# A change to a kernel

A Trainium2 kernel in raw Bass. Each change is traced through the code before it is run; then its result is given, and at the end why.

## The inputs

From the reference program:

~~~python
D_MODEL = 1024
BATCH = 1
SEQ = 256
DEPTH = 2
PLE_DIM = 256
DIFF_HEADS = 8
DIFF_HEAD_DIM = 64
DIFF_V_DIM = 2 * DIFF_HEAD_DIM
MLA_HEADS = 8
MLA_Q_RANK = 384
MLA_KV_RANK = 256
MLA_NOPE_DIM = 64
MLA_ROPE_DIM = 32
MLA_V_DIM = 64
ROPE_THETA = 10000.0
REL_BUCKETS = 32
REL_MAX_DIST = 128
DENSE_FF = 2816
N_EXPERTS = 8
TOP_K = 2
EXPERT_FF = 3584
EXPERT_BLOCK = 128
Q_BLOCK = 128
EPS = 1e-5
DEEPNORM_ALPHA = (2.0 * DEPTH) ** 0.25
DEEPNORM_BETA = (8.0 * DEPTH) ** -0.25
N_DENSE = (DEPTH + 1) // 2
N_MOE = DEPTH // 2
DIFF_Q_COLS = DIFF_HEADS * 2 * DIFF_HEAD_DIM
DIFF_K_COLS = DIFF_HEADS * 2 * DIFF_HEAD_DIM
DIFF_V_COLS = DIFF_HEADS * DIFF_V_DIM
GATE_COLS = 2 * D_MODEL
IN_SIZES = (DIFF_Q_COLS, DIFF_K_COLS, DIFF_V_COLS, MLA_Q_RANK, MLA_KV_RANK, MLA_ROPE_DIM, GATE_COLS)
IN_SPLIT_IDX = [sum(IN_SIZES[:j + 1]) for j in range(len(IN_SIZES) - 1)]
IN_COLS = sum(IN_SIZES)
GRID_W = 64
EPS_2 = 1e-6
A_HEADS = 8
A_KV_HEADS = 2
A_HEAD_DIM = 64
A_BLOCK = 128
def setup_inputs(seed=0):
    out = dict(first_inputs(seed))
    for name, value in second_inputs(seed + 1).items():
        if name != "x":
            out[name + "_2"] = value
    return out
def setup_inputs(seed=0):
    import zlib
    import numpy as np
    out = dict(_drawn_inputs(seed))
    spreads = {}
    factors = {'b_gate': 4.847,
     'diff_subln_g': 3.43,
     'mla_q_norm_g': 4.995,
     'mla_kv_norm_g': 7.088,
     'q_norm_g_2': 8.0,
     'k_norm_g_2': 8.0}
    for name, (base, spread) in spreads.items():
        noise = np.random.default_rng([zlib.crc32(name.encode()), seed]).standard_normal(out[name].shape)
        drawn = base * np.exp(spread * noise) if base else spread * noise
        out[name] = jnp.asarray(drawn.astype(out[name].dtype))
    for name, factor in factors.items():
        out[name] = (out[name] * factor).astype(out[name].dtype)
    return out
~~~

## The kernel

This version passes the check below. Parts that the changes do not touch are left out, as marked.

~~~python
import math
from contextlib import ExitStack
from dataclasses import dataclass
import concourse.bass as bass
from concourse import mybir
from concourse.alu_op_type import AluOpType as ALU
F32 = mybir.dt.float32
F32R = mybir.dt.float32r
I32 = mybir.dt.int32
I16 = mybir.dt.int16
ACT = mybir.ActivationFunctionType
AX = mybir.AxisListType
ALPHA = 4.0 ** 0.25
NEG = -1.0e30
NRAW = 5
# ... lines 16 to 36 left out
    def up(self, name, *keys, by=1):
        if name not in self.sems:
            self.sems[name] = self.new(name)
        self.n[name] = self.n.get(name, 0) + by
        for key in keys:
            self.found[key] = (self.sems[name], self.n[name])
        return self.sems[name], by
    def at(self, *key):
        if self.known is None:
            return None, 0
        return self.known[key]
    def counted(self):
        self.known, self.found, self.n = self.found, {}, {}
class Memory:
    def __init__(self, nc, ctx):
        self.nc, self.serial = nc, 0
        t = lambda name, shape, dt=F32, c=ctx, side=None: self.new(name, shape, dt, c, side)
        hl = lambda name, shape, c, side=None: (self.new(name + "h", shape, F32R, c, side),
                                                self.new(name + "l", shape, F32R, c, side))
        self.ps = [ctx.enter_context(nc.psum_tensor(f"ps{i}", [128, 1024], F32)) for i in range(4)]
# ... lines 57 to 61 left out
        self.ident = t("ident", [128, 128])
# ... lines 63 to 142 left out
    def second(self, t, hl, c):
        with ExitStack() as c0:
            self.gn, self.hrm = t("gn", [128, 1024], F32, c0), t("hrm", [128, 2, 1024], F32, c0)
        with ExitStack() as c0:
            self.gm, self.odn = t("gm", [128, 4, 2, 512], F32, c0), t("odn", [128, 2, 8, 64], F32, c0)
            with ExitStack() as c1:
                self.bd = t("bd", [128, 2, 32], F32, c1)
                self.qkv = t("qkv", [128, 3, 2, 512], F32, c1)
                self.mk, self.ng = t("mk", [128, 16, 64], F32, c1), t("ng", [128, 64], F32, c1)
                with ExitStack() as c2:
                    self.grid(t, hl, c2)
                with ExitStack() as c2:
                    self.delta(t, c2)
            self.md, self.obT3 = t("md", [128, 2, 1024], F32, c0), hl("obT2", [128, 4, 256], c0)
            self.mT2 = hl("mT2", [128, 8, 256], c0)
        self.hT2 = hl("hT2", [128, 22, 256], c)
        self.cwf = t("cwf", [128, 44, 3], F32, c)
        self.ci = [t(f"ci{k}", [128, 4, 258], F32, c) for k in range(2)]
        self.co = [t(f"co{k}", [128, 4, 256], F32, c) for k in range(2)]
# ... lines 162 to 187 stand in the diff
class Gemm:
    def __init__(self, stage, x, W, form, kt, n0, w, needs=()):
        self.stage, self.x, self.form, self.kt, self.n0, self.w, self.needs = stage, x, form, kt, n0, w, needs
        if form == "b":
# ... lines 192 to 194 left out
class Plan:
# ... lines 196 to 204 left out
        for step in self.order:
# ... lines 206 to 212 left out
    def mixer(self, i):
        a, m = self.a, self.m
        W = a["w_in"][i]
        xt = [("xT", "x0", 4)] if i == 0 else [("xT", "f0", 1)]
        job = []
        for nm, n0 in (("q", 0), ("k", 1024)):
            for cb in range(2):
                job += self.gemm((nm, i, cb), "qkv", m.xT, W, "b", 8, n0 + 512 * cb, 512, xt)
        for cb in range(2):
# ... lines 222 to 237 left out
        for hp in range(4):
# ... lines 239 to 253 left out
        job = []
        for cb in range(4):
            job += self.gemm(("g", i, cb), "gate", m.xT, W, "a", 8, 3744 + 512 * cb, 512, xt)
        for cb in range(2):
# ... lines 258 to 267 left out
        for cb in range(2):
# ... lines 269 to 271 left out
        for cb in range(2):
# ... lines 273 to 287 left out
        for cb in range(2):
# ... lines 289 to 318 left out
    def mixer2(self, l):
        a, m, o = self.a, self.m, self.order
        W = a["w_in_2"][l]
        o += [("rms", f"n{l}")]
        xt = [("xT", f"n{l}", 1)]
        din = []
        for j in range(3):
            din.append(self.gemm(("dc", l, j), "conv", m.xT, W, "b", 8, 768 + 512 * j, 512, xt))
        z = self.gemm(("z", l), "conv", m.xT, W, "a", 8, 2336, 512, xt)
        bd = self.gemm(("bd2", l), "conv", m.xT, W, "a", 8, 2304, 32, xt)
# ... lines 329 to 350 stand in the diff
        for cb in range(2):
            o += self.gemm(("wo2", l, cb), "merge2", m.mT2, a["w_out_2"][l], "a", 8, 512 * cb, 512,
                           [("mdT", l, 0), ("mdT", l, 1)])
    def delta(self, l, fill):
        o = self.order
        o += [("dd", l)]
        for t in range(2):
            o += [("kq", l, t), ("de", l, t, 0), ("de", l, t, 1), ("gram", l, t)]
        o += fill[0:1]
        for t in range(2):
            o += [("qkT", l, t, 0), ("qkT", l, t, 1)]
        o += fill[1:2]
# ... lines 363 to 370 stand in the diff
                    o += [("s1", l, 0, d, k - 1) for d in range(2)]
                o += [("lu", k) + c for c in K]
# ... lines 373 to 383 stand in the diff
        xt = [("xT", f"f2{l}", 1)]
        for cb in range(6):
            for k in range(2):
                o += self.gemm(("up", l, cb, k), "ffn2", m.xT, a["w_up_2"][l], "b", 8, 2816 * k + 512 * cb,
                               min(512, 2816 - 512 * cb), xt)
        o += [("fend", l)]
        for cb in range(2):
# ... lines 391 to 394 left out
        self.at = k.counts.at
        self.prev, self.next_unit, self.tiles = None, 0, 2
    def up(self, name, *keys):
        sem, by = self.c.up(name, *keys)
        self.prev = (sem, self.c.n[name])
        return sem, by
    def psum(self, *key):
        return self.m.ps[self.p.slot[key]]
# ... lines 403 to 439 left out
        self.prev, self.next_unit = state
class Tensor(Engine):
# ... lines 442 to 449 left out
    def fill(self, key, *free):
        while self.n % 4 in self.open:
            self.n += 1
        s = self.n % 4
        self.n += 1
        for f in self.free[s]:
            self.e.wait_ge(*self.at(*f))
        self.free[s] = free
        self.p.slot[key] = s
        return self.m.ps[s]
    def do(self, step):
        what, a = step[0], step[1:]
        if what == "u":
            self.unit(*a)
        elif what == "embed":
            self.e.wait_ge(*self.at("ld", "ident"))
            self.e.wait_ge(*self.at("ld", "x"))
# ... lines 467 to 505 left out
        elif what == "pT":
            self.e.wait_ge(*self.at("ld", "pf", a[0]))
# ... lines 508 to 519 left out
            for t in range(2):
                self.e.wait_ge(*self.at("rms", a[0], t))
                self.tile("ln", self.m.hrm, a[0], t)
        elif what == "ctr":
# ... lines 524 to 532 stand in the diff
            self.turn_scores("grid", self.m.sg_, ("gt",) + a, ("gexp",) + a, a[1] % 2, 4)
        elif what == "gp":
            self.grid_values(*a)
        elif what == "obT2":
            self.e.wait_ge(*self.at("ob2", a[0], 3))
            self.turned("grid", self.m.ob2, ("obT2",) + a, 0, 4)
        elif what in ("dd", "de", "kq", "gram", "qkT", "t0", "lq", "lu", "du", "s1", "s2"):
            self.delta(what, *a)
        elif what == "odT":
            self.e.wait_ge(*self.at("odn", a[0]))
            self.turned("merge2", self.m.odn[:, :, :, :].rearrange("p t h n -> p t (h n)"), ("odT",) + a, 0, 4)
# ... lines 544 to 557 left out
        ps = self.psum(*g)
# ... lines 559 to 585 left out
        ps = self.fill(key, key)
# ... lines 587 to 593 left out
        ps = self.fill(("xT", tag, t), ("xT", tag, t))
# ... lines 595 to 597 left out
    def heads(self, stage, src, key, h0, hc, dk):
        ps = self.fill(key, key)
        for h in range(hc):
            for t in range(2):
                ins = self.e.transpose(ps[0:dk, (h * 2 + t) * 128:(h * 2 + t + 1) * 128], src[:, t, h0 + h, 0:dk],
                                       self.m.ident[:, :])
        ins.then_inc(*self.up("turned_" + stage, ("full",) + key))
    def mla_scores(self, i, hp):
        e, m = self.e, self.m
        if hp == 0:
            for nm in ("hTq", "hTk"):
                for h0 in (0, 4):
                    e.wait_ge(*self.at(nm, i, h0))
        ps = self.fill(("ms", i, hp), ("ms", i, hp))
        for q in range(2):
            h = 2 * hp + q
            for part, o, n in PARTS:
                qo = 128 - 128 * part
                ins = e.matmul(ps[:, q * 512 + o:q * 512 + o + n], m.qTm[:, h, qo:qo + 128], m.kTm[:, h, 0:n],
                               start=True, stop=True)
        ins.then_inc(*self.up("mm_mla", ("full", "ms", i, hp)))
    def turn_scores(self, stage, s, key, ready, b, nb):
        self.e.wait_ge(*self.at(*ready))
        ps = self.fill(key, key)
# ... lines 622 to 626 left out
    def mla_values(self, i, hp):
        e, m, b = self.e, self.m, hp % 2
        ps = self.fill(("mp", i, hp), ("ob", i, hp))
        e.wait_ge(*self.at("mt", i, hp))
# ... lines 631 to 636 left out
        ins.then_inc(*self.up("mm_mla", ("full", "mp", i, hp)))
# ... lines 638 to 643 left out
        ps = self.fill(("ds", i, h), ("ds", i, h))
        for qo, o, n in ((128, 0, 256), (0, 256, 128)):
# ... lines 646 to 652 left out
        ps = self.fill(("dv", i, h), ("oa", i, h))
# ... lines 654 to 660 left out
        ps = self.psum("dv", i, h)
# ... lines 662 to 665 left out
        ins = e.matmul(ps[:, 512:640], m.wT[:, b, 256:384], v(0), start=True, stop=True)
        ins.then_inc(*self.up("mm_diff", ("full", "dv", i, h)))
        self.open.discard(self.p.slot["dv", i, h])
    def route(self):
        e, m = self.e, self.m
        ps = self.fill(("pos",), ("cnt",))
        e.wait_ge(*self.at("mask"))
        e.wait_ge(*self.at("ld", "tri"))
# ... lines 674 to 677 left out
        ins = e.matmul(ps[0:1, 16:24], m.tri[:, 1, 0:1], m.mask[:, 1, :], start=False, stop=True)
# ... lines 679 to 696 left out
        ps = self.fill(("turn", ex), ("selgT", ex))
# ... lines 698 to 704 left out
        ps = self.fill(("ac", ex, cb), ("hTe", ex, cb))
# ... lines 706 to 713 left out
        ps = self.fill(("sc", ex, cb), ("y", ex, cb))
# ... lines 715 to 721 left out
    def conv_turn(self, l, j):
        e, m = self.e, self.m
        key = ("ctr", l, j)
        ps = self.fill(key, key)
        e.wait_ge(*self.at("cv", l, j))
        for q in range(2):
            for k in range(4):
# ... lines 729 to 744 stand in the diff
        e, m, b = self.e, self.m, hp % 2
        ps = self.fill(("gp", l, hp), ("ob2", l, hp))
        e.wait_ge(*self.at("gt", l, hp))
        for q in range(2):
            vh = (2 * hp + q) // 4
            o = lambda t: ps[:, q * 512 + t * 64:q * 512 + t * 64 + 64]
            for t, k0 in ((1, 0), (0, 2)):
                e.matmul(o(t), m.pT2[:, b, q, k0 * 128:k0 * 128 + 128], m.va[:, 0, vh, :], start=True, stop=False)
                ins = e.matmul(o(t), m.pT2[:, b, q, k0 * 128 + 128:k0 * 128 + 256], m.va[:, 1, vh, :], start=False,
                               stop=True)
        ins.then_inc(*self.up("mm_grid", ("full", "gp", l, hp)))
    def delta(self, what, *a):
        if what in ("dd", "de", "kq", "gram", "qkT"):
            self.delta_front(what, *a)
        elif what == "s1" or what == "s2":
            self.delta_scan(what, *a)
        else:
            self.delta_inverse(what, *a)
    def delta_front(self, what, l, t=0, d=0):
        e, m = self.e, self.m
        key = (what, l, t, d) if what in ("de", "qkT") else (what, l, t) if what != "dd" else (what, l)
        if what == "dd":
            e.wait_ge(*self.at("ld", "mk", l))
# ... lines 768 to 796 left out
        elif what == "gram":
# ... lines 798 to 800 left out
            for j in range(2):
                for r_ in range(4):
                    for c in range(2):
                        for a_ in range(2):
                            hp, s = slice(64 * a_, 64 * a_ + 64), slice(64 * c, 64 * c + 64)
# ... lines 806 to 819 left out
    def delta_inverse(self, what, *a):
# ... lines 821 to 823 left out
        W, Q, R = m.W[d], m.Q[d], m.R[d]
# ... lines 825 to 860 left out
    def delta_scan(self, what, l, step, d, n):
# ... lines 862 to 864 left out
        S = m.S[d][(2 * step + n) % 2]
        before = (l, step, d, 0) if n else (l, 0, d, 1)
# ... lines 867 to 878 left out
        ps = self.fill(("s2",) + K4, ("od",) + K4)
# ... lines 880 to 882 left out
        ins.then_inc(*self.up("mm_delta", ("full", "s2") + K4))
# ... lines 884 to 890 left out
        ps = self.fill(key, free)
# ... lines 892 to 895 left out
def bands(ps, n=2):
    return ps[:, :].rearrange("p (t n) -> p t n", t=n)
def halves(x_):
    return x_.rearrange("p (r a n) -> p a r n", r=4, a=2)
class Scalar(Engine):
# ... lines 901 to 908 left out
    def high(self, stage, key, src, dst):
        self.e.wait_ge(*self.at("full", *key))
        self.e.activation(dst, src, ACT.Copy).then_inc(*self.up("hi_" + stage, ("hiT",) + key))
    def root(self, key):
        n = {"cq": (0, 2), "ck": (2, 4), "ln": (0, 2), "rms": (0, 2), "dn": (0, 16), "gn8": (0, 8), "gn2": (0, 2),
             "qk0": (0, 16), "qk1": (16, 32), "out": (0, 16)}[key[0]]
        r = self.m.rs[:, n[0]:n[1]]
        self.e.wait_ge(*self.at("rs", *key))
        self.e.activation(r, r, ACT.Sqrt).then_inc(*self.up("a_root", ("sqrt",) + key))
    def do(self, step):
        e, m, what, a = self.e, self.m, step[0], step[1:]
# ... lines 920 to 982 left out
        elif what == "pT":
            dst = m.pTe if a[0] == 0 else m.pTe1
            self.high("ple", ("pT",) + a, bands(self.psum("pT", *a), 4)[:, 0:2, :], dst[0][:, :, :])
        elif what == "route":
# ... lines 987 to 990 left out
            e.activation(m.xs[0][:, :, :], m.x[:, :, :], ACT.Copy).then_inc(*self.up("a_route", ("xsh",)))
        elif what == "gather":
            for d0 in (0, 4):
                key = ("xg", a[0], 0, d0)
                e.wait_ge(*self.at("full", *key))
                e.activation(m.xT[0][:, d0:d0 + 4, :], bands(self.psum(*key), 4), ACT.Copy) \
                    .then_inc(*self.up("a_moe", key))
        elif what == "turn":
            e.wait_ge(*self.at("full", "turn", a[0]))
            e.activation(m.selgT[:, :, :], bands(self.psum("turn", a[0]), 4)[:, 0:2, :], ACT.Copy) \
                .then_inc(*self.up("a_moe", ("selgT", a[0])))
        elif what == "across":
            ex, cb = a
            n = 128 * self.tiles
            e.wait_ge(*self.at("full", "ac", ex, cb))
            e.activation(m.hTe[0][:, 4 * cb:4 * cb + 4, 0:n], bands(self.psum("ac", ex, cb), 4)[:, :, 0:n], ACT.Copy) \
# ... lines 1007 to 1025 stand in the diff
            e.wait_ge(*self.at("full", "gt", *a))
            e.activation(m.pT2[:, a[1] % 2, :, :], bands(self.psum("gt", *a)), ACT.Copy) \
                .then_inc(*self.up("a_grid", ("gt",) + a))
        elif what == "obT2":
            self.high("grid", ("obT2",) + a, bands(self.psum("obT2", *a), 4), m.oaT2[0][:, :, :])
        elif what == "qknorm":
            self.root(("qk0", a[0]))
            self.root(("qk1", a[0]))
        elif what in ("dd", "de", "kq", "qkT", "t0", "lq", "du"):
            self.delta(what, *a)
# ... lines 1036 to 1043 left out
    def product(self, g, G):
        e, m, nm = self.e, self.m, g[0]
        if nm in ("bo", "bd", "wo", "w2", "w3", "pp", "e3", "oat", "od", "wo2", "dn"):
# ... lines 1047 to 1053 left out
        ps = self.psum(*g)
        if nm == "g":
            e.wait_ge(*self.at("ev", *g))
            e.activation(m.g[:, g[2]], m.g[:, g[2]], ACT.Sigmoid).then_inc(*self.up("a_gate", ("gate",) + g[1:]))
            return
        e.wait_ge(*self.at("full", *g))
        if nm in ("q", "k"):
            dst = m.qT if nm == "q" else m.kT
            e.activation(dst[:, 4 * g[2]:4 * g[2] + 4, :], bands(ps, 4), ACT.Copy).then_inc(*self.up("a_qkv", ("ev",) + g))
# ... lines 1063 to 1065 left out
        elif nm in ("cq", "ck"):
            dst = m.cq if nm == "cq" else m.ck
            e.activation(dst[:, :, :], bands(ps)[:, :, 0:G.w], ACT.Copy).then_inc(*self.up("a_latent", ("ev",) + g))
# ... lines 1069 to 1078 left out
        elif nm == "w1":
            if g[1]:
                e.wait_ge(*self.at("ev", "w3", g[1] - 1))
            e.activation(m.sgm[:, 0:2 * G.w], ps[:, 0:2 * G.w], ACT.Sigmoid).then_inc(*self.up("a_ffn", ("sgm", g[1])))
        elif nm == "pg":
# ... lines 1084 to 1086 left out
            e.activation(gE[:, :, :], bands(ps), ACT.Sigmoid).then_inc(*self.up("a_ple", ("ev",) + g))
        elif nm == "rt":
            e.activation(m.lgt[:, :, :], bands(ps)[:, :, 0:8], ACT.Copy).then_inc(*self.up("a_route", ("ev",) + g))
        elif nm == "e1":
# ... lines 1091 to 1094 left out
                e.wait_ge(*self.at("full", "sc", ex - 1, cb))
            e.activation(m.hb[:, cb % 2, 0:self.tiles, :], bands(ps)[:, 0:self.tiles, :], ACT.Sigmoid) \
                .then_inc(*self.up("a_moe", ("hbs", ex, cb)))
        elif nm == "e2":
# ... lines 1099 to 1107 stand in the diff
            self.beta(g, ps)
        elif nm == "gm":
            e.activation(m.gm[:, (g[2] + 2) % 4], bands(ps), ACT.Sigmoid).then_inc(*self.up("a_gate2", ("ev",) + g))
        elif nm == "qa":
            e.activation(m.qk[:, :, 0:8, :], ps[:, :].rearrange("p (t h n) -> p t h n", t=2, n=64), ACT.Copy) \
                .then_inc(*self.up("a_grid", ("ev",) + g))
        elif nm == "ka":
            pv = ps[:, :].rearrange("p (t h n) -> p t h n", t=2, n=64)
            e.activation(m.qk[:, :, 8:10, :], pv[:, :, 0:2, :], ACT.Copy)
            e.activation(m.va[:, :, :, :], pv[:, :, 2:4, :], ACT.Copy).then_inc(*self.up("a_grid", ("ev",) + g))
# ... lines 1118 to 1126 left out
    def convolved(self, l, cb, k):
        e, m = self.e, self.m
        n = min(512, 2816 - 512 * cb) // 128
        if k == 0:
            e.wait_ge(*self.at("ftap", l, cb, 0))
            e.activation(m.sgf[:, 0:n, :], m.co[0][:, 0:n, :], ACT.Sigmoid).then_inc(*self.up("a_ffn2", ("fsg", l, cb)))
# ... lines 1133 to 1136 left out
    def beta(self, g, ps):
        e, m, l = self.e, self.m, g[1]
        e.activation(m.bd[:, :, :], bands(ps)[:, :, 0:32], ACT.Copy).then_inc(*self.up("a_beta", ("ev",) + g))
        e.wait_ge(*self.at("ld", "al1", l))
        e.wait_ge(*self.at("ld", "al0", l))
# ... lines 1142 to 1147 left out
        e.activation(m.bd[:, :, 0:16], m.bd[:, :, 0:16], ACT.Sigmoid).then_inc(*self.up("a_beta", ("beta", l)))
    def heads(self, stage, key, dst, h0, hc, dk):
        self.e.wait_ge(*self.at("full", *key))
        self.e.activation(dst[:, h0:h0 + hc, :],
                          self.psum(*key)[0:dk, 0:hc * 256].rearrange("p (h n) -> p h n", h=hc), ACT.Copy) \
            .then_inc(*self.up("a_" + stage, key))
# ... lines 1154 to 1186 left out
    def delta(self, what, *a):
        e, m = self.e, self.m
        d = a[-1]
        if what == "dd":
            ps = self.psum("dd", *a)
            e.wait_ge(*self.at("sm0", *a))
            e.activation(m.dsm[:, 1], m.dsm[:, 0], ACT.Exp)
            e.activation(m.dsm[:, 2], m.dsm[:, 2], ACT.Exp)
            for a_ in range(2):
                hp = slice(64 * a_, 64 * a_ + 64)
                for c in range(2):
                    src = ps[hp, 512 * c + 64:512 * c + 96].rearrange("p (t r a) -> p t r a", t=2, a=2)[:, :, :, a_]
                    ins = e.activation(m.gt[hp, c], src, ACT.Exp)
            ins.then_inc(*self.up("a_delta", ("sme",) + a))
        elif what == "de":
            e.wait_ge(*self.at("e1", *a))
            e.activation(m.E[d], m.E[d], ACT.Exp, scale=-1.0).then_inc(*self.up("a_delta", ("e2",) + a))
        elif what == "kq":
            self.copy(("kq",) + a, ("kq",) + a, m.W[a[1]][:, :, :], 0, 1024, 2)
        elif what == "qkT":
            self.copy(("qkT",) + a, ("qkT",) + a, m.qkT[a[1]][d][:, :], 0, 512)
        elif what == "t0":
            self.copy(("t0",) + a, ("TT",) + a, m.W[d][:, 1, :], 0, 512)
        elif what == "lq":
            self.copy(("lq",) + a, ("q",) + a, m.Q[d][:, :], 0, 512)
        elif what == "du":
            self.copy(("du",) + a, ("u",) + a, m.u[d][:, :], 0, 512)
            e.wait_ge(*self.at("full", "dT", *a))
            for nm, dst, o in (("wT", m.dwT[d], 0), ("qdT", m.qdT[d], 256)):
                src = bands(self.psum("dT", *a))[:, :, o:o + 256].rearrange("p c (r n) -> p c r n", r=4)
                e.activation(dst[:, :, :].rearrange("p r (c n) -> p c r n", c=2), src, ACT.Copy) \
                    .then_inc(*self.up("a_delta", (nm,) + a))
    def copy(self, full, key, dst, o, n, parts=0):
# ... lines 1220 to 1223 left out
class Vector(Engine):
# ... lines 1225 to 1235 left out
    def rsqrt(self, key, dst, src, scale, eps, post=1.0):
        e = self.e
        e.wait_ge(*self.prev)
        e.tensor_scalar(dst, src, scale, eps, ALU.mult, ALU.add).then_inc(*self.up("d_root", ("rs",) + key))
        e.wait_ge(*self.at("sqrt", *key))
        e.reciprocal(dst, dst).then_inc(*self.up("d_root"))
        if post != 1.0:
            e.wait_ge(*self.prev)
            e.tensor_scalar(dst, dst, post, None, ALU.mult).then_inc(*self.up("d_root"))
    def do(self, step):
        e, m, what, a = self.e, self.m, step[0], step[1:]
# ... lines 1247 to 1268 left out
        elif what == "ms":
# ... lines 1270 to 1272 left out
            e.scalar_tensor_tensor(m.sm_[:, b], bands(self.psum("ms", *a))[:, :, 0:384], 96.0 ** -0.5, mb, ALU.mult,
                                   ALU.add).then_inc(*self.up("d_mla", ("ms",) + a))
# ... lines 1275 to 1310 left out
        elif what == "across":
            ex, cb = a
            n = 128 * self.tiles
            self.low("moe", ("hTe", ex, cb), bands(self.psum("ac", ex, cb), 4)[:, :, 0:n], m.hTe,
                     (ALL, slice(4 * cb, 4 * cb + 4), slice(0, n)))
        elif what == "scatter":
            yy = m.y1[:, :, 512 * a[1]:512 * a[1] + 512]
            e.wait_ge(*self.prev)
            e.wait_ge(*self.at("full", "sc", *a))
            e.tensor_tensor(yy, yy, bands(self.psum("sc", *a)), ALU.add).then_inc(*self.up("d_moe", ("y",) + a))
# ... lines 1321 to 1332 stand in the diff
            e.tensor_scalar(m.sg_[:, b], bands(self.psum("gs", *a)), 0.125, None, ALU.mult) \
                .then_inc(*self.up("d_grid", ("gs",) + a))
            self.maxima("grid", m.sg_, m.mxg, b, ((0, 0, 256), (1, 256, 256)), ("gmx",) + a)
        elif what == "gt":
            b = a[1] % 2
            e.wait_ge(*self.at("gexp", *a))
            e.reciprocal(m.smg[:, b, :], m.smg[:, b, :]).then_inc(*self.up("d_grid"))
        elif what == "gp":
            self.heads_out("grid", ("gp",) + a, m.smg, m.ob2, ("ob2",) + a)
        elif what == "obT2":
            self.low("grid", ("obT2",) + a, bands(self.psum("obT2", *a), 4), m.oaT2, (ALL, ALL, ALL))
        elif what == "qknorm":
            e.wait_ge(*self.at("ctr", a[0], 2))
# ... lines 1346 to 1348 left out
        elif what in ("dd", "de", "gram", "t0", "lu", "du"):
            self.delta(what, *a)
        elif what in ("s1", "s2"):
# ... lines 1352 to 1366 left out
    def tables(self):
        e, m = self.e, self.m
        e.wait_ge(*self.at("ld", "pq"))
        e.wait_ge(*self.at("ld", "pk"))
        e.wait_ge(*self.at("ld", "tb"))
        e.wait_ge(*self.at("ld", "cmask"))
# ... lines 1373 to 1380 left out
        for q, o, w in ((1, 0, 256), (0, 256, 128)):
# ... lines 1382 to 1385 left out
            e.tensor_tensor(m.n[:, o:o + w], m.n[:, o:o + w], m.ge[:, 0, 0:w], ALU.add).then_inc(*self.up("d_table"))
# ... lines 1387 to 1402 left out
    def angles(self):
        e, m = self.e, self.m
        e.wait_ge(*self.at("ld", "invf"))
# ... lines 1406 to 1416 left out
        c1, c2 = 6.28125, 0.0019350051879882812
# ... lines 1418 to 1428 left out
        e.tensor_scalar(m.r1[:, :, :], m.r1[:, :, :], math.pi / 2, None, ALU.add).then_inc(*self.up("d_angle"))
# ... lines 1430 to 1433 left out
        e.tensor_tensor(m.r1[:, :, :], m.r1[:, :, :], m.kc[:, :, :], ALU.add).then_inc(*self.up("d_angle"))
        e.wait_ge(*self.prev)
        e.tensor_scalar(m.r1[:, :, :], m.r1[:, :, :], pi, -pi, ALU.min, ALU.max).then_inc(*self.up("d_angle", ("angle2",)))
    def latent_norm(self, i):
        e, m = self.e, self.m
        e.wait_ge(*self.at("ev", "ck", i))
        for nm, dst, n, g, gn, o in (("cq", m.cq, 384, m.gq, "gq", 0), ("ck", m.ck, 256, m.gk, "gk", 2)):
# ... lines 1441 to 1446 left out
            e.wait_ge(*self.at("ld", gn, i))
# ... lines 1448 to 1451 left out
    def rope(self, i):
# ... lines 1453 to 1457 left out
        for t in range(2):
            for src, nh in ((q4[:, t, :, 64:96], 8), (m.ck[:, t, 256:288].unsqueeze(1), 1)):
                cs = m.cos[:, t, :].unsqueeze(1).broadcast_to([128, nh, 16])
                sn = m.sin[:, t, :].unsqueeze(1).broadcast_to([128, nh, 16])
                x1, x2 = src[:, :, 0:16], src[:, :, 16:32]
# ... lines 1463 to 1466 left out
                e.tensor_tensor(r[3], x2, cs, ALU.mult).then_inc(*self.up("d_rope"))
# ... lines 1468 to 1478 left out
    def heads_out(self, stage, full, sm, ob, key):
        e, hp, b = self.e, full[2], full[2] % 2
# ... lines 1481 to 1545 left out
    def layernorm(self, tag):
        e, m, x, i = self.e, self.m, self.m.x, int(tag[1])
        y = {"m": m.x, "f0": m.y0, "f1": m.y1}[tag if tag[0] == "f" else "m"]
        g, b, gn, bn = {"m": (m.lg, m.lb, "lg", "lb"), "f0": (m.fg, m.fb, "fg", "fb"),
# ... lines 1550 to 1575 left out
    def product(self, g, G):
        e, m, nm = self.e, self.m, g[0]
        if nm in ("q", "k", "v", "cq", "ck", "uq", "ukv", "pg", "rt", "e2", "dc", "gm", "qa", "ka"):
            return
        ps = self.psum(*g)
# ... lines 1581 to 1599 left out
        elif nm in ("bd", "od"):
            dst, gate = (m.m, m.g) if nm == "bd" else (m.md, m.gm)
            if nm == "bd":
                e.wait_ge(*self.at("gate", g[1], g[2]))
            e.wait_ge(*self.at("full", *g))
            e.tensor_tensor(dst[:, :, cols], bands(ps), gate[:, g[2]], ALU.mult).then_inc(*self.up("d_merge", ("ev",) + g))
            e.wait_ge(*self.prev)
            e.tensor_tensor(dst[:, :, cols], dst[:, :, cols], gate[:, 2 + g[2]], ALU.add) \
                .then_inc(*self.up("d_merge", ("m" if nm == "bd" else "md",) + g[1:]))
        elif nm in ("wo", "w2"):
            dst = m.x if nm == "wo" else m.y0
# ... lines 1611 to 1613 left out
        elif nm in ("wo2", "dn"):
            e.wait_ge(*self.at("full", *g))
            e.tensor_tensor(m.x[:, :, cols], m.x[:, :, cols], bands(ps), ALU.add).then_inc(*self.up("d_x", ("ev",) + g))
# ... lines 1617 to 1629 left out
        elif nm == "pp":
# ... lines 1631 to 1635 left out
            e.tensor_tensor(y[:, :, cols], y[:, :, cols], gE[:, :, :], ALU.add).then_inc(*self.up("d_ple", ("py",) + g[1:]))
# ... lines 1637 to 1645 left out
        elif nm == "z":
            e.wait_ge(*self.at("zsg", g[1]))
            e.tensor_tensor(m.zs[:, :, :], bands(ps), m.zs[:, :, :], ALU.mult).then_inc(*self.up("d_conv", ("ev",) + g))
        elif nm == "oat":
            e.wait_ge(*self.at("ev", "gm", g[1], g[2]))
# ... lines 1651 to 1653 left out
    def route(self):
        e, m = self.e, self.m
        e.wait_ge(*self.at("ev", "rt"))
        e.wait_ge(*self.at("ld", "rv"))
# ... lines 1658 to 1679 left out
        e.tensor_scalar(m.g12[:, 1, :], m.g12[:, 0, :], 1.0, None, ALU.add).then_inc(*self.up("d_route"))
# ... lines 1681 to 1691 left out
        ps = self.psum("pos")
# ... lines 1693 to 1700 left out
    def select(self, ex):
        e, m = self.e, self.m
        if ex == 0:
            e.wait_ge(*self.prev)
            e.wait_ge(*self.at("ld", "iota"))
# ... lines 1706 to 1714 left out
    def rms(self, tag):
# ... lines 1716 to 1720 left out
        e.wait_ge(*self.at("ld", "gn", tag))
# ... lines 1722 to 1725 left out
    def head_norm(self, sem, key, x3, n, g, sq, o, scale, post, done, first=()):
        e, m = self.e, self.m
        r = m.rs[:, o:o + n]
        e.tensor_tensor(sq, x3, x3, ALU.mult).then_inc(*self.up(sem, *first))
        e.wait_ge(*self.prev)
        e.reduce_sum(r, sq, AX.X).then_inc(*self.up(sem))
        self.rsqrt(key, r, r, scale, 1e-6, post=post)
        e.wait_ge(*self.prev)
        e.tensor_tensor(x3, x3, r.unsqueeze(2).broadcast_to([128, n, 64]), ALU.mult).then_inc(*self.up(sem, done))
# ... lines 1735 to 1770 stand in the diff
        cs, sn = tb(0), tb(1)
        r = [m.sqa[:, k, :].rearrange("p (h a n) -> p h a n", h=10, a=2) for k in range(4)]
        if t == 0:
            e.wait_ge(*self.at("ld", "gr", l))
        e.tensor_tensor(r[0], x1, cs, ALU.mult)
        e.tensor_tensor(r[1], x2, sn, ALU.mult)
        e.tensor_tensor(r[2], x1, sn, ALU.mult)
# ... lines 1778 to 1784 stand in the diff
        dtb = m.al[:, 1, :].unsqueeze(1).broadcast_to([128, 2, 16])
        alb = m.al[:, 0, :].unsqueeze(1).broadcast_to([128, 2, 16])
        e.wait_ge(*self.at("ev", *g))
        e.wait_ge(*self.at("ld", "al1", l))
        e.tensor_tensor(dl, dl, dtb, ALU.add).then_inc(*self.up("d_beta"))
# ... lines 1790 to 1794 left out
        e.tensor_scalar(m.sp[:, :, :], m.sp[:, :, :], 1.0, None, ALU.add).then_inc(*self.up("d_beta", ("sp2", l)))
        e.wait_ge(*self.at("sp3", l))
        e.scalar_tensor_tensor(dl, dl, 0.0, m.sp[:, :, :], ALU.max, ALU.add).then_inc(*self.up("d_beta"))
        e.wait_ge(*self.prev)
        e.scalar_tensor_tensor(dl, dl, -1.0, alb, ALU.mult, ALU.mult).then_inc(*self.up("d_beta", ("dl", l)))
    def delta(self, what, *a):
# ... lines 1801 to 1803 left out
        heads = lambda x_: x_.rearrange("p (h n) -> p h n", h=8)
        mask = lambda k: m.mk[:, k, :].unsqueeze(1).broadcast_to([128, 8, 64])
        sm = lambda k, t, d_: m.dsm[:, k, t, 8 * d_:8 * d_ + 8]
        if what == "dd":
# ... lines 1808 to 1819 left out
            e.tensor_tensor(m.dsm[:, 3], m.dsm[:, 1], m.bd[:, :, 0:16], ALU.mult).then_inc(*self.up("d_delta", ("sm3", l)))
# ... lines 1821 to 1829 left out
        elif what == "gram":
# ... lines 1831 to 1833 left out
            for d in range(2):
                e.wait_ge(*self.at("e2", *a, d))
                e.tensor_tensor(halves(m.A[t][d]), product(0), halves(m.E[d]), ALU.mult).then_inc(*self.up("d_delta", ("A0",) + a + (d,)))
# ... lines 1837 to 1857 left out
        else:
# ... lines 1859 to 1864 left out
            e.tensor_tensor(heads(m.Q[d][:, :]), qh, wide(sm(1, t, d)), ALU.mult).then_inc(*self.up("d_delta", ("qf",) + K))
            e.tensor_tensor(heads(m.kd[d][:, :]), kh, wide(sm(2, t, d)), ALU.mult).then_inc(*self.up("d_delta", ("kd",) + K))
    def delta_scan(self, what, l, step, d, n):
# ... lines 1868 to 1871 left out
        part = lambda nm: bands(self.psum(nm, *K4))[r, :, 0:256].rearrange("p a (r n) -> p a r n", r=4)
        if what == "s1":
# ... lines 1874 to 1877 left out
            e.wait_ge(*self.at("full", "s1", *K4))
            e.tensor_tensor(halves(m.u[d][r, :]), halves(m.u[d][r, :]), part("s1"), ALU.subtract) \
# ... lines 1880 to 1884 left out
        ps = self.psum("s2", *K4)
        sv = ps[:, 0:256].rearrange("p (r n) -> p r n", r=4)
        e.wait_ge(*self.at("full", "s2", *K4))
        if first:
            e.tensor_copy(new[:, :, :], sv).then_inc(*self.up("d_delta", ("S",) + K4))
        else:
            e.wait_ge(*self.at("sg", *K4))
            e.tensor_tensor(new[:, :, :], new[:, :, :], sv, ALU.add).then_inc(*self.up("d_delta", ("S",) + K4))
# ... lines 1893 to 1896 left out
        else:
            e.tensor_tensor(oo, oo, ps[r, 512:1024], ALU.add).then_inc(*self.up("d_delta", ("od",) + K4))
        if not first:
            e.wait_ge(*self.prev)
            e.wait_ge(*self.at("full", "sq", *K4))
            e.tensor_tensor(halves(oo), halves(oo), part("sq"), ALU.add).then_inc(*self.up("d_delta", ("oq",) + K4))
    def delta_end(self, l):
# ... lines 1904 to 1907 left out
        e.wait_ge(*self.at("ld", "ng", l))
# ... lines 1909 to 1911 left out
        e.tensor_tensor(of, of, m.zs[:, :, :], ALU.mult).then_inc(*self.up("d_delta", ("odn", l)))
    def convolve(self, l, cb, k):
# ... lines 1914 to 1916 left out
        if (cb, k) == (0, 0):
            e.wait_ge(*self.at("ld", "cwf", l))
# ... lines 1919 to 1921 left out
        for tap in range(3):
            e.wait_ge(*self.prev)
            for c in range(n):
                wc = m.cwf[:, 22 * k + 4 * cb + c, tap:tap + 1]
# ... lines 1926 to 1938 left out
class Pool(Engine):
# ... lines 1940 to 1960 left out
        for step in self.p.order:
            self.do(step)
    def do(self, step):
        e, m, w, what, a = self.e, self.m, self.a, step[0], step[1:]
# ... lines 1965 to 2045 left out
    def delta_decayed(self, l, t, d):
        e, m = self.e, self.m
        heads = lambda x_: x_.rearrange("p (h n) -> p h n", h=8)
# ... lines 2049 to 2055 left out
    def delta_mask(self, k, l, step, d):
        e, m, K = self.e, self.m, (l, step, d)
        t = step if d == 0 else 1 - step
        heads = lambda x_: x_.rearrange("p (h n) -> p h n", h=8)
# ... lines 2060 to 2068 left out
class Sync(Engine):
# ... lines 2070 to 2072 left out
    def run(self):
        e, m, p = self.e, self.m, self.p
        e.wait_ge(*self.at("ld", "x"))
        for u, (W, k0, kc, n0, w) in enumerate(p.units):
# ... lines 2077 to 2079 left out
            dst = m.raw[u % NRAW][:, 0:kc * w].rearrange("p (c n) -> p c n", c=kc)
            e.dma_start(dst, src).then_inc(*self.c.up(f"raw{u % NRAW}", ("raw", u), by=16))
        for cb in range(2):
# ... lines 2083 to 2123 left out
def constants():
# ... lines 2125 to 2134 left out
    grid = np.stack([np.cos(ang), np.sin(ang)], 1).astype(f).reshape(2, 128, 2, 32).transpose(1, 0, 2, 3)
# ... lines 2136 to 2171 left out
~~~

## The check

Each version is built for the chip and then run in the instruction-level simulator with its race detector on. The run must end, and the outputs must be finite and agree with the reference within bounds. A version can fail by a data race, a semaphore race, a deadlock, NaN or inf, wrong values, a read of memory that it has not written, or a refusal by the build. The simulator fills memory that was never written with NaN and refuses most reads of bytes that still belong to an earlier tile.

## Change 1, to the kernel above

~~~diff
--- before.py
+++ after.py
@@ -162,26 +162,28 @@
         self.sgf = t("sgf", [128, 4, 256], F32, c)
     def grid(self, t, hl, c):
         self.ob2 = t("ob2", [128, 2, 512], F32, c)
+        self.sqd = t("sqd", [128, 16, 64], F32, c)
+        self.sgd = self.sqd[:, :, :].rearrange("p (c k) n -> p c (k n)", c=4)
         with ExitStack() as c1:
-            self.cw, self.cin = t("cw", [128, 12, 5], F32, c1), t("cin", [128, 4, 260], F32, c1)
-            self.cv, self.sgd = t("cv", [128, 4, 256], F32, c1), t("sgd", [128, 4, 256], F32, c1)
+            self.cw, self.cin = t("cw", [128, 12, 5], F32, c1), [t(f"cin{k}", [128, 4, 260], F32, c1) for k in range(2)]
+            self.cv = t("cv", [128, 4, 256], F32, c1)
             self.al, self.sp = t("al", [128, 2, 16], F32, c1), t("sp", [128, 2, 16], F32, c1)
             self.qk, self.va = t("qka", [128, 2, 10, 64], F32, c1), t("va", [128, 2, 2, 64], F32, c1)
+            self.kk2 = t("kk2", [128, 2, 2, 2, 64], F32, c1)
             self.gr, self.gg = t("gr", [128, 2, 2, 32], F32, c1), t("gga", [128, 2, 64], F32, c1)
             self.sqa = t("sqa", [128, 4, 320], F32, c1)
-            self.qT2, self.kT2 = t("qT2", [64, 8, 256], F32, c1), t("kT2", [64, 2, 256], F32, c1)
+            self.qT2, self.kT2 = t("qT2", [128, 4, 256], F32, c1), t("kT2", [128, 2, 256], F32, c1)
             self.sg_, self.pT2 = t("sg_", [128, 2, 2, 512], F32, c1), t("pT2", [128, 2, 2, 512], F32, c1)
             self.mxg, self.smg = t("mxg", [128, 2, 4], F32, c1), t("smg", [128, 2, 4], F32, c1)
-        self.sqd, self.oaT2 = t("sqd", [128, 16, 64], F32, c), hl("oaT2", [128, 4, 256], c)
+        self.oaT2 = hl("oaT2", [128, 4, 256], c)
     def delta(self, t, c):
         two = lambda name, shape: [t(f"{name}{d}", shape, F32, c) for d in range(2)]
         self.dsm, self.gt = t("sm4", [128, 4, 2, 16], F32, c), t("gt", [128, 2, 2, 8], F32, c)
         self.S = [[t(f"S{d}{k}", [128, 4, 64], F32, c) for k in range(2)] for d in range(2)]
         self.R, self.W, self.Q = two("R", [128, 8, 128]), two("W", [128, 2, 512]), two("Q", [128, 512])
         self.E = [r[:, 0:4, :].rearrange("p a b -> p (a b)") for r in self.R]
-        every = t("A", [128, 4, 512], F32, c)
-        self.A = [[every[:, 2 * tt + d, :] for d in range(2)] for tt in range(2)]
-        self.zs = every[:, 0:2, :]
+        self.A = [[self.gm[:, 3, d, :] for d in range(2)], two("A", [128, 512])]
+        self.zs = t("zs", [128, 2, 512], F32, c)
         self.qkT = [[t(f"qkT{tt}{d}", [128, 512], F32, c) for d in range(2)] for tt in range(2)]
         self.u, self.dwT = two("u", [128, 512]), two("wT", [128, 4, 128])
         self.qdT, self.kd = two("qdT", [128, 4, 128]), two("kd", [128, 512])
@@ -329,22 +331,23 @@
         job = []
         for col in range(4):
             job += self.gemm(("gm", l, col), "gate", m.xT, W, "a", 8, 2848 + 512 * col, 512, xt)
-        o += [("cstart", l)] + din[0]
+        o += [("cstart", l)]
         o += self.gemm(("qa", l), "grid", m.xT, W, "a", 8, 0, 512, xt)
         o += self.gemm(("ka", l), "grid", m.xT, W, "a", 8, 512, 256, xt)
-        o += [("taps", l, 0), ("gnorm", l, 0)] + din[1] + [("ctr", l, 0)]
-        o += [("gnorm", l, 1), ("taps", l, 1)] + din[2] + [("ctr", l, 1), ("gT", l), ("gs", l, 0), ("taps", l, 2)]
-        gate, fill = job, [("ctr", l, 2)] + bd + job[0:4]
-        for hp in range(4):
-            if hp < 3:
-                o += [("gs", l, hp + 1)]
-            o += fill[0:2] + [("gt", l, hp)] + fill[2:3] + [("gp", l, hp)]
-            del fill[0:3]
-        o += fill + [("obT2", l), ("qknorm", l)]
+        tap = lambda j, *k: [("tap", l, j, k_) for k_ in k]
+        gs, gt, gp = ([(nm, l, hp) for hp in range(4)] for nm in ("gs", "gt", "gp"))
+        u = din[0] + din[1] + job[0:4] + din[2] + bd + job[4:6]
+        o += [u[0], ("gn", l, 0, 0), u[1], ("gn", l, 0, 1), ("gr", l, 0)]
+        o += [u[2], ("gn", l, 1, 0), u[3], ("gn", l, 1, 1), ("gr", l, 1), ("gT", l)]
+        o += [u[4], gs[0], u[5]] + tap(0, 0, 1) + [u[6], gs[1]] + tap(0, 2, 3) + [u[7], gt[0]] + tap(0, 4)
+        o += [u[8], ("silu", l, 0), gp[0], gs[2], gt[1], u[9], ("ctr", l, 0)] + tap(1, 0, 1) + [gp[1], u[10]] + tap(1, 2, 3)
+        o += [gs[3], gt[2], u[11]] + tap(1, 4) + [("silu", l, 1), gp[2], gt[3], u[12], ("ctr", l, 1)] + tap(2, 0, 1)
+        o += [gp[3], u[13]] + tap(2, 2, 3, 4) + [("obT2", l), ("silu", l, 2)]
         for cb in range(2):
             o += self.gemm(("oat", l, cb), "gate", m.oaT2, a["w_o_attn_2"][l], "a", 4, 512 * cb, 512, [("obT2", l)])
-        self.delta(l, gate[4:] + z)
-        o += [("dend", l), ("odT", l)]
+            o += [("ctr", l, 2), ("qknorm", l)] if cb == 0 else []
+        self.delta(l, z + job[6:])
+        o += [("odT", l)]
         for cb in range(2):
             o += self.gemm(("od", l, cb), "merge2", m.obT3, a["w_o_dn_2"][l], "a", 4, 512 * cb, 512, [("odT", l)])
         o += [("mdT", l, 0), ("mdT", l, 1)]
@@ -363,8 +366,6 @@
         for step in range(2):
             K = [(l, step, d) for d in range(2)]
             o += [("t0",) + k for k in K]
-            if step == 0:
-                o += fill[2:4]
             for k in range(1, 6):
                 o += [("lq", k) + c for c in K]
                 if step == 1 and k < 3:
@@ -373,11 +374,9 @@
                 if step == 1 and k < 3:
                     o += [("s2", l, 0, d, k - 1) for d in range(2)]
             o += [("du",) + k for k in K]
-        o += fill[4:5]
-        o += [("s1", l, 1, d, 0) for d in range(2)] + [("s2", l, 1, d, 0) for d in range(2)]
-        o += fill[5:6]
-        o += [("s1", l, 1, d, 1) for d in range(2)] + [("s2", l, 1, d, 1) for d in range(2)]
-        o += fill[6:]
+        for n in range(2):
+            o += [("s1", l, 1, d, n) for d in range(2)] + [("s2", l, 1, d, n) for d in range(2)]
+        o += [("dend", l)] + fill[2:]
     def ffn2(self, l):
         a, m, o = self.a, self.m, self.order
         o += [("rms", f"f2{l}"), ("fstart", l)]
@@ -524,9 +523,7 @@
             self.conv_turn(*a)
         elif what == "gT":
             self.e.wait_ge(*self.at("grope", a[0], 1))
-            for h0 in (0, 4):
-                self.heads("grid", self.m.qk, ("gTq", a[0], h0), h0, 4, 64)
-            self.heads("grid", self.m.qk, ("gTk", a[0], 0), 8, 2, 64)
+            self.grid_turn(a[0])
         elif what == "gs":
             self.grid_scores(*a)
         elif what == "gt":
@@ -729,16 +726,30 @@
                 ins = e.transpose(ps[:, q * 512 + k * 128:q * 512 + k * 128 + 128], m.cv[:, k, q * 128:q * 128 + 128],
                                   m.ident[:, :])
         ins.then_inc(*self.up("turned_conv", ("full",) + key))
+    def grid_turn(self, l):
+        e, m = self.e, self.m
+        ps = self.fill(("gTq", l), ("gTq", l))
+        for r in range(4):
+            for t in range(2):
+                o = (r * 2 + t) * 128
+                ins = e.transpose(ps[:, o:o + 128], m.qk[:, t, 2 * r:2 * r + 2, :].rearrange("p h n -> p (h n)"),
+                                  m.ident[:, :])
+        ins.then_inc(*self.up("turned_grid", ("full", "gTq", l)))
+        ps = self.fill(("gTk", l), ("gTk", l))
+        for g in range(2):
+            for t in range(2):
+                o = (g * 2 + t) * 128
+                ins = e.transpose(ps[:, o:o + 128], m.kk2[:, t, g, :, :].rearrange("p a n -> p (a n)"), m.ident[:, :])
+        ins.then_inc(*self.up("turned_grid", ("full", "gTk", l)))
     def grid_scores(self, l, hp):
         e, m = self.e, self.m
         if hp == 0:
-            e.wait_ge(*self.at("gTk", l, 0))
+            e.wait_ge(*self.at("gTk", l))
         ps = self.fill(("gs", l, hp), ("gs", l, hp))
-        for q in range(2):
-            h = 2 * hp + q
-            for part, o in ((0, 0), (1, 256)):
-                qo = 128 - 128 * part
-                ins = e.matmul(ps[:, q * 512 + o:q * 512 + o + 256], m.qT2[:, h, qo:qo + 128], m.kT2[:, h // 4, :],
+        for o, qo in ((0, 128), (256, 0)):
+            for q in range(2):
+                r = slice(64 * q, 64 * q + 64)
+                ins = e.matmul(ps[:, q * 512 + o:q * 512 + o + 256], m.qT2[r, hp, qo:qo + 128], m.kT2[r, hp // 2, :],
                                start=True, stop=True)
         ins.then_inc(*self.up("mm_grid", ("full", "gs", l, hp)))
     def grid_values(self, l, hp):
@@ -1007,19 +1018,19 @@
                 .then_inc(*self.up("a_moe", ("hiT", "hTe", ex, cb)))
         elif what == "rms":
             self.rms(a[0])
-        elif what == "taps":
+        elif what == "silu":
             e.wait_ge(*self.at("tap", *a))
-            e.activation(m.sgd[:, :, :], m.cv[:, :, :], ACT.Sigmoid).then_inc(*self.up("a_conv", ("tsg",) + a))
+            e.activation(m.sgd, m.cv[:, :, :], ACT.Sigmoid).then_inc(*self.up("a_conv", ("tsg",) + a))
         elif what == "ctr":
             e.wait_ge(*self.at("full", "ctr", *a))
             e.activation(m.qkv[:, a[1]], bands(self.psum("ctr", *a)), ACT.Copy).then_inc(*self.up("a_conv", ("ctr",) + a))
-        elif what == "gnorm":
-            self.root(("gn8",) + a)
-            self.root(("gn2",) + a)
+        elif what == "gn":
+            self.root((("gn8", "gn2")[a[2]],) + a[0:2])
         elif what == "gT":
-            for h0 in (0, 4):
-                self.heads("grid", ("gTq", a[0], h0), m.qT2, h0, 4, 64)
-            self.heads("grid", ("gTk", a[0], 0), m.kT2, 0, 2, 64)
+            for nm, dst, n in (("gTq", m.qT2, 4), ("gTk", m.kT2, 2)):
+                e.wait_ge(*self.at("full", nm, *a))
+                e.activation(dst[:, :, :], bands(self.psum(nm, *a), 4)[:, 0:n, :], ACT.Copy) \
+                    .then_inc(*self.up("a_grid", (nm,) + a))
         elif what == "gs":
             self.soft("grid", m.sg_, m.mxg, m.smg, a[1] % 2, ((0, 0, 256), (1, 256, 256)), ("gmx",) + a, ("gexp",) + a)
         elif what == "gt":
@@ -1099,9 +1110,9 @@
             e.activation(m.hb[:, g[2], 0:self.tiles, :], bands(ps)[:, 0:self.tiles, :], ACT.Copy) \
                 .then_inc(*self.up("a_moe", ("ev",) + g))
         elif nm == "dc":
-            if g[2]:
-                e.wait_ge(*self.at("tap", g[1], g[2] - 1))
-            e.activation(m.cin[:, :, 2:258], bands(ps, 4), ACT.Copy).then_inc(*self.up("a_conv", ("ev",) + g))
+            if g[2] == 2:
+                e.wait_ge(*self.at("tap", g[1], 0))
+            e.activation(m.cin[g[2] % 2][:, :, 2:258], bands(ps, 4), ACT.Copy).then_inc(*self.up("a_conv", ("ev",) + g))
         elif nm == "z":
             e.activation(m.zs[:, :, :], bands(ps), ACT.Sigmoid).then_inc(*self.up("a_conv", ("zsg", g[1])))
         elif nm == "bd2":
@@ -1321,12 +1332,19 @@
         elif what == "rms":
             self.rms(a[0])
         elif what == "cstart":
-            e.memset(m.cin[:, :, 0:2], 0.0)
-            e.memset(m.cin[:, :, 258:260], 0.0).then_inc(*self.up("d_conv"))
-        elif what == "taps":
-            self.taps(*a)
-        elif what == "gnorm":
+            for k in range(2):
+                e.memset(m.cin[k][:, :, 0:2], 0.0)
+                ins = e.memset(m.cin[k][:, :, 258:260], 0.0)
+            ins.then_inc(*self.up("d_conv", ("edges", a[0])))
+        elif what == "tap":
+            self.tap(*a)
+        elif what == "silu":
+            e.wait_ge(*self.at("tsg", *a))
+            e.tensor_tensor(m.cv[:, :, :], m.cv[:, :, :], m.sgd, ALU.mult).then_inc(*self.up("d_conv", ("cv",) + a))
+        elif what == "gn":
             self.grid_norm(*a)
+        elif what == "gr":
+            self.grid_rope(*a)
         elif what == "gs":
             b = a[1] % 2
             e.wait_ge(*self.at("full", "gs", *a))
@@ -1735,36 +1753,37 @@
         if g is not None:
             e.wait_ge(*self.prev)
             e.tensor_tensor(x3, x3, g.unsqueeze(1).broadcast_to([128, n, 64]), ALU.mult).then_inc(*self.up(sem, done))
-    def taps(self, l, j):
-        e, m = self.e, self.m
-        if j == 0:
-            e.wait_ge(*self.at("ld", "cw", l))
-        e.wait_ge(*self.at("ev", "dc", l, j))
-        if j:
-            e.wait_ge(*self.at("full", "ctr", l, j - 1))
-        for k in range(5):
-            e.wait_ge(*self.prev)
-            for c in range(4):
-                wc = m.cw[:, 4 * j + c, k:k + 1]
-                if k == 0:
-                    ins = e.tensor_scalar(m.cv[:, c, :], m.cin[:, c, 0:256], wc, None, ALU.mult)
-                else:
-                    ins = e.scalar_tensor_tensor(m.cv[:, c, :], m.cin[:, c, k:k + 256], wc, m.cv[:, c, :], ALU.mult,
-                                                 ALU.add)
-            ins.then_inc(*self.up("d_conv", ("tap", l, j)))
-        e.wait_ge(*self.at("tsg", l, j))
-        e.tensor_tensor(m.cv[:, :, :], m.cv[:, :, :], m.sgd[:, :, :], ALU.mult).then_inc(*self.up("d_conv", ("cv", l, j)))
-    def grid_norm(self, l, t):
-        e, m = self.e, self.m
+    def tap(self, l, j, k):
+        e, m, cin = self.e, self.m, self.m.cin[j % 2]
+        if k == 0:
+            if j == 0:
+                e.wait_ge(*self.at("ld", "cw", l))
+                e.wait_ge(*self.at("edges", l))
+            else:
+                e.wait_ge(*self.at("full", "ctr", l, j - 1))
+            e.wait_ge(*self.at("ev", "dc", l, j))
+        else:
+            e.wait_ge(*self.at("tapped", l, j, k - 1))
+        for c in range(4):
+            wc = m.cw[:, 4 * j + c, k:k + 1]
+            if k == 0:
+                ins = e.tensor_scalar(m.cv[:, c, :], cin[:, c, 0:256], wc, None, ALU.mult)
+            else:
+                ins = e.scalar_tensor_tensor(m.cv[:, c, :], cin[:, c, k:k + 256], wc, m.cv[:, c, :], ALU.mult, ALU.add)
+        ins.then_inc(*self.up("d_conv", ("tapped", l, j, k), ("tap", l, j)))
+    def grid_norm(self, l, t, gi):
+        e, m = self.e, self.m
+        o, n = (0, 8) if gi == 0 else (8, 2)
+        s3 = m.sqa[:, 0:2, :].rearrange("p a b -> p (a b)").rearrange("p (h n) -> p h n", n=64)[:, 0:n, :]
         e.wait_ge(*self.at("ev", "ka", l))
         e.wait_ge(*self.prev)
-        for nm, o, n, gi in (("gn8", 0, 8, 0), ("gn2", 8, 2, 1)):
-            s3 = m.sqa[:, 0:2, :].rearrange("p a b -> p (a b)").rearrange("p (h n) -> p h n", n=64)[:, 0:n, :]
-            if t == 0:
-                e.wait_ge(*self.at("ld", "gg", l, gi))
-            self.head_norm("d_grid", (nm, l, t), m.qk[:, t, o:o + n, :], n, m.gg[:, gi, :], s3, 0, 1.0 / 64, 1.0,
-                           ("gnd", l, t, gi))
-            e.wait_ge(*self.prev)
+        if t == 0:
+            e.wait_ge(*self.at("ld", "gg", l, gi))
+        self.head_norm("d_grid", (("gn8", "gn2")[gi], l, t), m.qk[:, t, o:o + n, :], n, m.gg[:, gi, :], s3, 0, 1.0 / 64, 1.0,
+                       ("gnd", l, t, gi))
+    def grid_rope(self, l, t):
+        e, m = self.e, self.m
+        e.wait_ge(*self.prev)
         x5 = m.qk[:, t].rearrange("p h (a s n) -> p h a s n", a=2, s=2)
         x1, x2 = x5[:, :, :, 0, :], x5[:, :, :, 1, :]
         tb = lambda k: m.gr[:, t, k, :].rearrange("p (a n) -> p a n", a=2).unsqueeze(1).broadcast_to([128, 10, 2, 16])
@@ -1778,7 +1797,10 @@
         e.tensor_tensor(r[3], x2, cs, ALU.mult).then_inc(*self.up("d_grid"))
         e.wait_ge(*self.prev)
         e.tensor_tensor(x1, r[0], r[1], ALU.subtract)
-        e.tensor_tensor(x2, r[3], r[2], ALU.add).then_inc(*self.up("d_grid", ("grope", l, t)))
+        e.tensor_tensor(x2, r[3], r[2], ALU.add).then_inc(*self.up("d_grid"))
+        e.wait_ge(*self.prev)
+        e.tensor_copy(m.kk2[:, t], m.qk[:, t, 8:10, :].unsqueeze(2).broadcast_to([128, 2, 2, 64])) \
+            .then_inc(*self.up("d_grid", ("grope", l, t)))
     def beta(self, g):
         e, m, l = self.e, self.m, g[1]
         dl = m.bd[:, :, 16:32]
~~~

### Trace

1. Diff hunks in order.
   - Memory: `sqd` moves ahead of `c1` and `sgd` becomes its view. `cin` doubles, `kk2` is new, `qT2`/`kT2` become 128 partitions. `A[0]` becomes `self.gm[:, 3, d, :]`, `A[1]` gets its own tensors, `zs` gets its own tensor.
   - `mixer2`: new order of units, taps, norms and scores. The last gate units `job[6:]` follow `z` in `fill`, and `dend` moves into `delta`.
   - Plan `delta`: `fill[2:]` goes after `dend`.
   - Tensor: `grid_turn`, and row-tiled `grid_scores`.
   - Scalar: `silu`, `gn`, `gT`, and the `dc` evacuation by parity.
   - Vector: `cstart`, `tap`, `silu`, `grid_norm`, `grid_rope` with `kk2`.

2. Unit counts. `u` holds `din[0] + din[1] + job[0:4] + din[2] + bd + job[4:6]`. Index `u[13]` is used, so 14 entries are needed. With two units per eight-chunk gemm, the sum is 2+2+4+2+2+2 = 14. The old slice `job[0:4]` and the unit form are consistent with two each, but the body of `gemm` is left out. Under that count `u[0:2]` is dc0, `u[2:4]` dc1, `u[4:8]` gates 0 and 1, `u[8:10]` dc2, `u[10:12]` bd2, and `u[12:14]` gate 2. Gate 3 remains in `job[6:]`.

3. Are both `cin` buffers safe? dc0 writes `cin[0]`, dc1 writes `cin[1]`, and dc2 returns to `cin[0]` after `wait_ge(*self.at("tap", g[1], 0))`. `up` is called five times with the key `("tap", l, j)`, so `found` keeps the last count, tap 4. The tap 4 step for j=0 stands before `u[8]`, and dc2 completes at `u[9]`, so there is no cycle. The edge columns 0:2 and 258:260 are written by `cstart`; tap (0,0) waits for `edges`. Scalar writes only 2:258.

4. Is `cv` protected between taps? Tap k waits for `("tapped", l, j, k - 1)`, the first tap waits for the previous `ctr` transpose, and `silu` on Vector waits for `tsg`. Scalar waits for the final tap. For j=1, tap 0 follows the step `("ctr", l, 0)`, which waits for `cv`. Each read and overwrite has a wait. `sgd` for j=1 is written after `("tap", l, 1)`; its first tap waited for full ctr 0, which waited for the Vector silu that read `sgd`. That chain closes the reuse.

5. Does `sgd` collide with `sqd`? `("silu", l, 2)` precedes `("qknorm", l)`, and Vector's `qknorm` waits for `("ctr", a[0], 2)`. That ctr follows the Tensor transpose, which follows silu 2. The last reader of `sgd` is therefore finished. Sizes agree: 16·64 = 1024 and 4·256 = 1024.

6. Row-tiled scores. For q=0, rows 0:64 and output columns 0:512 are used, which is bank 0 of the tensor. For q=1, rows 64:128 and columns 512:1024 are used, bank 1. The Trainium skill's PSUM page forbids two row tiles writing one bank at once. Here each bank gets one row tile only, so no collision arises within a `gs`. Only the last matmul increments, and matmuls complete in program order.

7. Head layout. The transpose of `qk[:, t, 2r:2r+2, :]` places head 2r on partitions 0:64 and 2r+1 on 64:128, at block r. `grid_scores` reads `qT2[r, hp, ...]`, giving heads 2hp and 2hp+1. `kk2` holds each key head twice, so `kT2[64:128, g]` equals `kT2[0:64, g]`; `hp // 2` equals `(2hp+q) // 4`. `kk2` is written after `wait_ge(*self.prev)` on the rope result and before `grope`, and Tensor waits for `grope` t=1, later on the same semaphore.

8. Norm and rope. `grid_norm` starts with waits for `ev ka` and `prev`. The intervening step between the two norms is a product unit or nothing. The root reads `rs` by key; gn8 finishes before gn2 overwrites `rs`, through `prev`. The printed lines leave no gap there.

9. Who owns `gm[3]` while delta runs? Scalar writes `m.gm[:, (g[2] + 2) % 4]`. Column 0 goes to slot 2, column 1 to slot 3, column 2 to slot 0, column 3 to slot 1. Hence slot 3 holds the second attention gate, evacuated at `u[7]`.

10. How is slot 3 consumed? `oat` waits for `("ev", "gm", g[1], g[2])`, so cb=1 uses column 1, slot 3. Its arithmetic lines are left out. The reader is printed: `od` computes `md = ps * gate[:, g[2]]` and then adds `gate[:, 2 + g[2]]` with `gate = m.gm`. For cb=1 the addend is `gm[:, 3]`. It must carry the gated attention output from `oat`, because `md` itself is overwritten by the product and nothing else is added there.

11. What writes slot 3 between those points? Both `oat` gemms are emitted before `self.delta(l, z + job[6:])`, and both `od` gemms after it. Inside delta, `gram` for t=0 runs `e.tensor_tensor(halves(m.A[t][d]), product(0), halves(m.E[d]), ALU.mult)`. With t=0 and d=0,1 the destination is `gm[:, 3, 0, :]` and `gm[:, 3, 1, :]`, the full 2 × 512 of slot 3 on all partitions. Every value of the attention contribution for columns 512:1024 is replaced.

12. Is slot 3 restored later? The only gate units after delta's `dend` are `job[6:]`, column 3, which go to slot (3+2)%4 = 1. Slot 1 is the one not yet filled during delta; slot 3 is live. No printed step rewrites slot 3 before `od` cb=1.

13. Does this appear first as a race? `A0` and `oat` both write from Vector, and `gram` on Vector depends on PSUM and `e2`. The `od` addition is also on Vector and follows `odT`, which follows all delta steps that consume `A`. The overwriting is program-ordered and well separated by waits on later work. The data are written, so neither an unwritten read nor NaN follows; matrix products scaled by exponentials remain finite.

14. `zs` and `z`. Its tensor is now separate and is filled at the front of delta. `dend` reads it before any later reuse. `job[6:]` after `dend` writes slot 1, and `od` cb=1 multiplies by it after its evacuation, though the printed lines do not show the wait for it on Vector. That ordering would be secondary.

15. Weighing. The loss of the cb=1 attention addend is certain on every schedule: half of the merged columns of the second mixer add delta's `A[0]` matrices. The step 14 point is only possible. The run is forecast to finish with finite outputs that disagree with the reference.

Verdict before the run: it gives wrong values (chance of passing: 4 in 100).

### Result

The version failed with a data race.

~~~text
RaceCondition: Single-core race (core 0)
WRITE(oaT2h_145) without proper synchronization with prior op READ(cin0_128) which is DVE instruction #1509, but this WRITE is only synchronized with DVE instructions through #1507.
Prior Instruction I-10582 : DVE TensorScalarPtr wait:S[d_conv]>=15 out=[dt.float32@cv_130_set:[[1024, 128], [1, 256]]] in=[dt.float32@cin0_128_set+2:[[1040, 128], [1, 256]], dt.float32@cw_127_set+42:[[60, 128], [1, 1]], dt.float32@cv_130_set:[[1024, 128], [1, 256]]] op0=AluOpType.mult reverse0=False op1=AluOpType.add reverse1=False apply_transpose=False is_tensor_scalar_addr=False is_scalar_tensor_tensor=True is_tensor_tensor_scan=False negate_second_output=False 
Current Instruction I-5675 : ACT Activation wait:S[turned_grid]>=7 out=[dt.float32r@oaT2h_145_set:[[1024, 128], [1, 1024]]] in=[dt.float32@ps3_set:[[1024, 128], [1, 1024]], 0, 1, 0] func=ActivationFunctionType.Copy  update:S[hi_grid]++1
~~~

## Trying a fix

The message sets Scalar's write of `oaT2h`, `wait:S[turned_grid]>=7`, against DVE #1509, a read of `cin0+2` and `cw+42`. As 42 = (4·2+0)·5+2, that read is tap (2, 2), chunk 0. `oaT2` is allocated after `c1` closes, on the bytes of `cw` and `cin`. The changed order puts `tap(2, 2, 3, 4)` behind `gp[3]`, but the obT2 transpose waits only for `ob2` 3, so Scalar may copy while those taps read. One repair is to have Scalar wait for the last tap. `silu` 2 already holds that wait, so it goes before `obT2`. Steps 9 to 12 also hold: `A[0]` overlays live `gm` slot 3. Slot 1 is idle until `job[6:]` fills it after `dend`, so `A[0]` belongs there.

~~~diff
--- before.py
+++ after.py
@@ -183,5 +183,5 @@
         self.R, self.W, self.Q = two("R", [128, 8, 128]), two("W", [128, 2, 512]), two("Q", [128, 512])
         self.E = [r[:, 0:4, :].rearrange("p a b -> p (a b)") for r in self.R]
-        self.A = [[self.gm[:, 3, d, :] for d in range(2)], two("A", [128, 512])]
+        self.A = [[self.gm[:, 1, d, :] for d in range(2)], two("A", [128, 512])]
         self.zs = t("zs", [128, 2, 512], F32, c)
         self.qkT = [[t(f"qkT{tt}{d}", [128, 512], F32, c) for d in range(2)] for tt in range(2)]
@@ -343,5 +343,5 @@
         o += [u[8], ("silu", l, 0), gp[0], gs[2], gt[1], u[9], ("ctr", l, 0)] + tap(1, 0, 1) + [gp[1], u[10]] + tap(1, 2, 3)
         o += [gs[3], gt[2], u[11]] + tap(1, 4) + [("silu", l, 1), gp[2], gt[3], u[12], ("ctr", l, 1)] + tap(2, 0, 1)
-        o += [gp[3], u[13]] + tap(2, 2, 3, 4) + [("obT2", l), ("silu", l, 2)]
+        o += [gp[3], u[13]] + tap(2, 2, 3, 4) + [("silu", l, 2), ("obT2", l)]
         for cb in range(2):
             o += self.gemm(("oat", l, cb), "gate", m.oaT2, a["w_o_attn_2"][l], "a", 4, 512 * cb, 512, [("obT2", l)])
~~~

Scalar's `silu` 2 waits for tap (2, 4), so its later obT2 copy follows every read of `cin0` and `cw`. No cycle arises, since the taps need neither step. Slot 1 gets gate 3 only after the delta steps that consume `A`, and `od` likely sees it through Scalar's later odT copy. No space or count changes. Hidden overlays between the grid and delta tensors, in left-out lines, are the main remaining risk. Chance of passing: 77 in 100.

The patched version passed the check.

The run confirms that the two hunks together pass, though the patched version was not run on a chip; neither hunk was tested alone. It cures the race by placing Scalar's obT2 copy after the last taps, and also after Scalar's `silu` 2. By the printed lines an explicit wait for `("tap", l, 2)` before that copy should also do, though it was not run. The try's "waits only for `ob2` 3" is too narrow: `fill` also has `for f in self.free[s]`.

## Why change 1 failed

The rule that decides the case comes from the message: overlapping SBUF accesses on two engines, at least one of them a write, need a wait chain between them. In the original kernel `("taps", l, 2)` preceded the `gp` steps, so the `ob2` signal followed the last tap and the obT2 transpose carried that order to Scalar. A chip could be harmed too: the Trainium skill's architecture page calls unsynced concurrent access a real hazard, and a late tap would read attention data.

For the `gm` overlay the rule is liveness: a slot may be lent only between its last reader and its next writer.

The trace in hindsight. No step placed `oaT2` in memory. Step 1 recorded that `sqd` moved ahead of `c1`, and step 5 compared only `sgd` with `sqd`. Step 3 asked whether both `cin` buffers were safe but considered only the `dc` writes and `cstart`, assuming that nothing else owns those bytes.

Steps 9 to 12 named a different fault, `A[0]` over `gm[:, 3]`. It is likely real, though not run in isolation: the race stopped the check, and the patched version removes both. Step 15 ranked that fault first, and step 13 looked for a race only around it. Step 15's forecast that the run would finish with finite outputs was false, because the race detector stopped it.

To carry over. When tiles or scopes move in an overlaid layout, or steps are interleaved, list which old tile each later tile covers, and check that the writer's semaphore chain follows that tile's last use, read or write, on every engine.
